# A change to a kernel

A Trainium2 kernel in raw Bass. Each change is traced through the code before it is run; then its result is given, and at the end why.

## The inputs

From the reference program:

~~~python
D_MODEL = 1024
BATCH = 1
SEQ = 1024
DEPTH = 2
DEC_BATCH = 8
DEC_SEQ = 16
PAST_LEN = 256
CHUNK = 64
HEAD_DIM = 64
D_MIX = D_MODEL
D_CONV = D_MIX // 4
CONV_WIDTH = 3
D_ATTN = D_MIX // 2
ATTN_HEADS = D_ATTN // HEAD_DIM
KV_HEADS = 2
GQA_GROUP = ATTN_HEADS // KV_HEADS
D_KV = KV_HEADS * HEAD_DIM
WINDOW = 128
WIN_CHUNKS = WINDOW // CHUNK
ROPE_DIM = HEAD_DIM // 4
ROPE_THETA = 500000.0
D_GMLP = D_MIX // 4
GMLP_HEADS = D_GMLP // HEAD_DIM
GMLP_CHUNK = 128
D_FF = 4 * D_MODEL
D_IN_PROJ = 3 * D_CONV + D_ATTN + 2 * D_KV + 2 * D_GMLP
EPS = 1e-6
kernel_name = "hymba_style_streaming_conv_swa_gmlp"
_drawn_inputs = setup_inputs
def setup_inputs(seed: int = 0) -> dict:
    key = jax.random.key(seed)
    ks = jax.random.split(key, 20)
    f32 = jnp.float32
    def nrm(k, shape, s):
        return jax.random.normal(k, shape, f32) * s
    w_buf = min(WINDOW, PAST_LEN)
    return {
        "x_prompt": nrm(ks[0], (BATCH, SEQ, D_MODEL), 1.0),
        "x_sample": nrm(ks[1], (DEC_BATCH, DEC_SEQ, D_MODEL), 1.0),
        "cache_conv": nrm(ks[2], (DEPTH, DEC_BATCH, CONV_WIDTH - 1, D_CONV), 1.0),
        "cache_k": nrm(ks[3], (DEPTH, DEC_BATCH, w_buf, KV_HEADS, HEAD_DIM), 1.0),
        "cache_v": nrm(ks[4], (DEPTH, DEC_BATCH, w_buf, KV_HEADS, HEAD_DIM), 1.0),
        "w_norm1": 1.0 + nrm(ks[5], (DEPTH, D_MODEL), 0.02),
        "w_in": nrm(ks[6], (DEPTH, D_MODEL, D_IN_PROJ), D_MODEL ** -0.5),
        "w_conv": nrm(ks[7], (DEPTH, CONV_WIDTH, D_CONV), CONV_WIDTH ** -0.5),
        "attn_sinks": nrm(ks[8], (DEPTH, ATTN_HEADS), 1.0),
        "gmlp_ln_g": 1.0 + nrm(ks[9], (DEPTH, D_GMLP), 0.02),
        "gmlp_ln_b": nrm(ks[10], (DEPTH, D_GMLP), 0.02),
        "w_spatial": nrm(ks[11], (DEPTH, GMLP_HEADS, GMLP_CHUNK, GMLP_CHUNK), GMLP_CHUNK ** -0.5),
        "b_spatial": 1.0 + nrm(ks[12], (DEPTH, GMLP_HEADS, GMLP_CHUNK), 0.1),
        "w_group_norm": 1.0 + nrm(ks[13], (DEPTH, D_MIX), 0.02),
        "w_out": nrm(ks[14], (DEPTH, D_MIX, D_MODEL), D_MIX ** -0.5),
        "w_norm2": 1.0 + nrm(ks[15], (DEPTH, D_MODEL), 0.02),
        "w_ff1": nrm(ks[16], (DEPTH, D_MODEL, D_FF), D_MODEL ** -0.5),
        "w_ff2": nrm(ks[17], (DEPTH, D_FF, D_MODEL), D_FF ** -0.5),
        "w_norm_final": 1.0 + nrm(ks[18], (D_MODEL,), 0.02),
    }
def setup_inputs(seed=0):
    import zlib
    import numpy as np
    out = dict(_drawn_inputs(seed))
    spreads = {}
    factors = {'attn_sinks': 6.944,
     'gmlp_ln_g': 21.339,
     'gmlp_ln_b': 20.396,
     'w_group_norm': 2.885,
     'w_norm2': 2.678,
     'w_norm_final': 24.488}
    for name, (base, spread) in spreads.items():
        noise = np.random.default_rng([zlib.crc32(name.encode()), seed]).standard_normal(out[name].shape)
        drawn = base * np.exp(spread * noise) if base else spread * noise
        out[name] = __import__('jax').numpy.asarray(drawn.astype(out[name].dtype))
    for name, factor in factors.items():
        out[name] = (out[name] * factor).astype(out[name].dtype)
    return out
~~~

## The kernel

This version passes the check below. Parts that the changes do not touch are left out, as marked.

~~~python
from contextlib import ExitStack
import numpy as np
import concourse.bass as bass
from concourse import mybir
F32 = mybir.dt.float32
F32R = mybir.dt.float32r
ALU = mybir.AluOpType
ACT = mybir.ActivationFunctionType
AX_X = mybir.AxisListType.X
P = 128
D = 1024
SEQ = 1024
# ... lines 13 to 24 left out
T = (SEQ + DEC_BATCH * DEC_SEQ) // P
TS = T - 1
ROWS = T * P
KD = D // P
# ... lines 29 to 36 left out
LAG = (1, 4)
U_KVG, U_U, U_CONV, U_Q, U_OUT, U_FF, U_END = 0, 8, 12, 24, 32, 48, 60
# ... lines 39 to 41 left out
HALF = 4
ORDER = ("P1", "P2", "P5", "P6", "P3", "P7", "P4")
FGROUPS = FB // HALF
STAGES = FGROUPS * len(ORDER)
OPS = HALF * STAGES
# ... lines 47 to 49 left out
PAIRS = HALF * STAGES
# ... lines 51 to 63 left out
    def __init__(self, nc, ctx, name, plan, now, by=1, primed=None):
# ... lines 65 to 67 left out
        self.now, self.by, self.n, self.seen = now, by, 0, {}
# ... lines 69 to 71 left out
    def tick(self, key=None):
        if self.now["l"] == 0:
            self.n += self.by
            self.seen[key] = self.n
        return self.sem, self.by
    def at(self, key):
        n = self.plan.get(key, self.by)
        return self.sem, self.now["l"] * self.plan.get("total", self.by) + n + self.base
# ... lines 80 to 88 left out
def program(nc, io, plan):
# ... lines 90 to 93 left out
    with ExitStack() as ctx:
        cursor = [16512]
        def place(name, shape, dt=F32, at=None):
            size = int(np.prod(shape[1:])) * 4
            if at is None:
                at = cursor[0]
                cursor[0] += (size + 15) // 16 * 16
            return nc.alloc_sbuf_tensor_at(name, shape, dt, offset=at, align_bytes=16)
# ... lines 102 to 107 left out
        base_r = cursor[0]
# ... lines 109 to 111 left out
        h_all = place("h_all", [P, 2, KD, ROWS], F32R)
# ... lines 113 to 132 left out
        cs_out = place("cs_out", [DEC_BATCH, 2, 256], at=base_n + 5120)
        cp_out = place("cp_out", [2, 256], at=base_n + 4096)
        utmp = place("utmp", [P, 2, GW], at=base_n + 8192)
        squares = place("squares", [P, D], at=base_u + 25600)
        kn = place("kn", [P, 2, P], at=base_u + 29696)
        vn = place("vn", [P, 3, 256], at=base_u + 30720)
        wnat = place("wnat", [P, 4, P], at=base_u + 33792)
        base_h = base_u - 2 * KD * ROWS * 4
        ring_all = place("ring_all", [P, 2, KD, ROWS], F32R, at=base_h)
        b_all = place("b_all", [P, 2, KD, ROWS], at=base_h)
        z_all = place("z_all", [P, 2, KD, ROWS], F32R, at=base_h)
        s1 = place("s1", [P, 2, 4, HR], F32R, at=base_n)
        s2 = place("s2", [P, 2, 4, HR], F32R, at=base_x)
        s3 = place("s3", [P, 2, 4, HR], F32R, at=base_x + 8 * HR * 4)
        s1_full = place("s1_full", [P, 2, 4, HR], at=base_n)
        s2_full = place("s2_full", [P, 2, 4, HR], at=base_x)
        s3_full = place("s3_full", [P, 2, 4, HR], at=base_x + 8 * HR * 4)
        f_rows = {"P1": h_all[:, :, 0:4, 0:HR], "P2": h_all[:, :, 4:8, 0:HR], "P4": h_all[:, :, 4:8, HR:ROWS],
                  "P3": h_all[:, :, 0:4, HR:ROWS], "P5": s1[:], "P6": s2[:], "P7": s3[:]}
        ring = [place("ring0", [P, HALF, 2, 512], F32R, at=base_n)[:],
                ring_all[:, :, 0:4, 0:512].rearrange("p h j n -> p j h n"),
                ring_all[:, :, 4:8, 0:512].rearrange("p h j n -> p j h n"),
                place("ring3", [P, HALF, 2, 512], F32R, at=base_u + 9216)[:]]
        y_rows = [b_all[:, h, k:k + 2, 0:512] for h in range(2) for k in range(0, KD, 2)]
        y_rows.append(xn[:, 0, :].rearrange("p (k n) -> p k n", k=2))
        b11 = raw[:]
        last_in = ring_all[:, 0, 4:8, HR:HR + 512].rearrange("p j (h c n) -> p j h c n", h=2, c=2)
        b21 = b_all[:, 1, 4:8, HR:HR + 512]
        b12 = b_all[:, 0, 0:4, HR:HR + 512]
        b22 = b_all[:, 1, 0:4, HR:HR + 512]
        zh = [z_all[:, 0, :, at:at + 64] for at in (512, HR + 512)]
        zl = [z_all[:, 1, :, at:at + 64] for at in (512, HR + 512)]
        part = [place(f"part{p}", [P, 512], at=base_u + 2048 * p) for p in range(HALF)]
        s_one = place("s_one", [P, 512], at=base_u + 34816)
        s_two = place("s_two", [P, 512], at=base_u + 30720)
# ... lines 168 to 173 stand in the diff
        cosb = place("cosb", [P, T, ROPE])
        sinb = place("sinb", [P, T, ROPE])
        base_l = cursor[0]
        lng = place("lng", [P, 256])
        lnb = place("lnb", [P, 256])
        sqg = place("sqg", [P, 2, P], at=base_l)
        last_op = place("last_op", [P, 2, 2, P], F32R, at=base_l)
        vmix = place("vmix", [P, P], at=base_l + 1024)
        wcT = place("wcT", [P, 2, 3])
        gcT = place("gcT", [P, KD])
        sink = place("sink", [P, 2, HEADS])
        sink1 = place("sink1", [P, 1])
        ccT = place("ccT", [P, 2, 16])
        ones = place("ones", [P, HEADS])
        nhalf = place("nhalf", [P, 4])
        rtA = place("rtA", [P, HEADS, ROPE])
        rtB = place("rtB", [P, HEADS, ROPE])
        ss = place("ss", [P, T])
        ms = place("ms", [P, T])
        rs = place("rs", [P, T])
        bst = place("bst", [P, 6])
        mv = place("mv", [P, 2, 2])
        ve = place("ve", [P, 2])
        rln = place("rln", [P, 2])
        sg = place("sg", [P, T, 4])
        rG = place("rG", [P, T, 4])
        mx = place("mx", [P, HEADS])
        sd = place("sd", [P, HEADS])
        es = place("es", [P, HEADS])
        den = place("den", [P, HEADS])
        nmx = place("nmx", [P, HEADS])
        assert cursor[0] <= 229344, cursor[0]
        ps = ctx.enter_context(nc.psum_tensor("ps", [P, 8, 512], F32))
# ... lines 207 to 210 left out
        now = {"l": 0}
# ... lines 212 to 246 left out
        pair_done, x_added, e_added = plain("pair_done"), plain("x_added"), plain("e_added")
# ... lines 248 to 262 left out
        prep_T, ws_done, kc_done, ws_zero = sig("prep_T"), sig("ws_done"), sig("kc_done"), sig("ws_zero")
# ... lines 264 to 306 left out
        def row_parts(b):
            first, second = q[:, (2 * b) % 4, :], q[:, (2 * b + 1) % 4, :]
            return {"P1": first[:, 0:512], "P2": second[:, 0:512], "P4": second[:, 512:SEQ], "P5": s_one[:],
                    "P6": s_two[:], "P3": s_one[:], "P7": first[:, 512:SEQ]}
# ... lines 311 to 323 left out
            return 1 if kind_of(n) in ROW_RAW else 2
        def raw_rows_sent(b):
            return raw_sent[b % 2], 16 * len(ROW_RAW) * (now["l"] * (FB // 2) + b // 2 + 1)
        def ring_split(n, j):
            done = (n // len(ORDER)) * len(ROW_RAW) + ROW_RAW.index(kind_of(n))
            return HALF * (now["l"] * FGROUPS * len(ROW_RAW) + done) + j + 1
        s_rows = (s1[:], s2[:], s3[:], h_all[:, :, 0:4, HR:ROWS])
        s_full = tuple(view[:, 1] for view in (s1_full, s2_full, s3_full)) + (b_all[:, 1, 0:4, HR:ROWS],)
        def quarter(b, chunk, half):
            return q[:, (2 * b + chunk) % 4, half * HR:(half + 1) * HR].rearrange("p (g n) -> p g n", g=2)
        def product_banks(kind):
            return ps[:, FBANK[kind]:FBANK[kind] + 2, 0:HG]
        def ring_landed(n):
            each = sum(ring_dmas(m) for m in range(n % 4, STAGES, 4))
            return ring_in[n % 4], 16 * (now["l"] * each + sum(ring_dmas(m) for m in range(n % 4, n + 1, 4)))
        def pair_count(n, p):
            return now["l"] * PAIRS + HALF * n + p + 1
        def kind_of(n):
            return ORDER[n % len(ORDER)]
        def sum_count(grp, which, j):
            return now["l"] * SUMS + (grp * 4 + which) * HALF + j + 1
        def pair_bank(n, p):
            return (6, 7, 4, 5, 0, 1)[(HALF * n + p) % 6]
        def final_order(layers):
            return (0, 1, 2, 3, 8, 4, 5, 6, 7) if layers == DEPTH else tuple(range(T))
        def slot_free(i, l):
            j = i - 8
            return l * (j + 1 + U_END) if j < 0 else l * UNITS + j + 1
        def raw_landed(n):
            attn = [u for u in range(U_OUT, U_OUT + 16) if (u - U_OUT) // 4 % 2]
            halves = len([u for u in attn if u <= n and u % RAW == n % RAW])
            return 16 * (now["l"] * (UNITS // RAW + 8 // RAW) + n // RAW + 1 + halves)
        def released(i):
            return w_used.count(now["l"] * UNITS + (i + 1))
# ... lines 358 to 364 stand in the diff
                return None
            part, j = (i - U_OUT) // 4 % 2, (i - U_OUT) % 4
            k = 2 + j if part else (0, 1, 6, 7)[j]
            return gcT[:, k:k + 1]
        def ids_of_w1(b):
            return U_FF + 4 * b
        def load_x(engine, tiles):
            for t in tiles:
                src = x_prompt[0, tile(t), :] if t < TS else x_sample.rearrange("b s d -> (b s) d")
                engine.dma_start(x[:, t, :], src).then_inc(x_in[t], 16)
        @block.sync
        def _(sp):
            load_x(sp, (0,))
            sp.dma_start(gN[:], w_norm1[0:1, :].broadcast_to([P, D])).then_inc(*g1_in.tick(None))
            in_rows = w_in.rearrange("l d e -> (l d) e")
            out_rows = w_out.rearrange("l d e -> (l d) e")
            in_k = w_in.rearrange("l (k p) e -> (l k) p e", p=P)
            ff1_k = w_ff1.rearrange("l (k p) e -> (l k) p e", p=P)
            def load(dst, src, signal, key=None):
                sp.dma_start(dst, src, allow_slow_non_contiguous=True).then_inc(*signal.tick(key))
            def gate_tables():
                l = now["l"]
                load(lng[:], ln_g[bass.ds(l, 1), :].broadcast_to([P, 256]), gate_in)
                load(lnb[:], ln_b[bass.ds(l, 1), :].broadcast_to([P, 256]), gate_in)
                for g in range(4):
                    load(bspT[64 * (g % 2):64 * (g % 2) + 64, g // 2, :],
                         b_spatial[l, g:g + 1, :].broadcast_to([64, P]), gate_in, "last")
                load(wnat[:], w_spatial[l].rearrange("g i j -> i g j"), gate_in, "wnat")
            def unit(n, shift, dst, src):
                l, s = now["l"], n % RAW
                if isinstance(shift, int) and n < RAW:
                    sp.wait_ge(*w_ready.count(l * (UNITS + n - RAW + 1)))
                else:
                    sp.wait_ge(*w_ready.count(l * UNITS + shift + (n - RAW + 1)))
# ... lines 399 to 402 left out
            def cols_unit(n, shift, ks, k0, c0):
                s = n % RAW
                dst = raw[:, s, :].rearrange("p (k e) -> p k e", k=4)
                unit(n, shift, dst, ks[bass.ds(k0, 4), :, bass.ds(c0, P)].rearrange("k p e -> p k e"))
            def w1_units(n, shift, f0):
                for c in range(2):
                    for hk in range(2):
                        cols_unit(n + 2 * c + hk, shift, ff1_k, now["l"] * KD + 4 * hk, f0 + c * P)
            def store_ops(b, ks):
                for k in ks:
# ... lines 413 to 438 left out
            def load_ring(n):
                grp = n // len(ORDER)
                if n >= 4:
                    sp.wait_ge(pair_done, pair_count(n - 4, HALF - 1))
# ... lines 443 to 451 left out
            def f_units(b):
# ... lines 453 to 456 left out
                for j in range(4):
                    c, hk = divmod(j, 2)
                    k0, c0 = now["l"] * KD + 4 * hk, (2 * b + c) * P
# ... lines 460 to 473 left out
            for l in range(DEPTH):
                now["l"] = l
                for k in range(KD):
                    if l == 0 and k == RAW:
                        load_x(sp, (2,))
                    unit(U_KVG + k, 0, raw[:, k % RAW, :].rearrange("p (a e) -> p a e", a=2),
# ... lines 480 to 484 left out
                sp.wait_ge(*ws_zero.at(None))
                sp.nop(nofuse=True)
                for b in range(DEC_BATCH):
                    load(wsS[16 * b:16 * b + 16, :, 16 * b:16 * b + 16], wsT[0:16, :, 0:16], diag_in, "last")
                for c in range(2):
                    for hk in range(2):
                        cols_unit(U_U + 2 * c + hk, 0, in_k, l * KD + 4 * hk, COL_U + c * P)
                for cb in range(6):
# ... lines 493 to 500 left out
                    for hk in range(2):
                        cols_unit(U_CONV + 2 * cb + hk, 0, in_k, l * KD + 4 * hk, col)
                for k in range(KD):
# ... lines 504 to 566 left out
                for grp in range(FGROUPS):
                    m = grp * len(ORDER)
                    for n in range(m + 4, m + 4 + len(ORDER)):
                        if n < STAGES:
# ... lines 571 to 582 left out
                if l + 1 < DEPTH:
                    sp.wait_ge(t_made, (l + 1) * SUMS)
                    sp.wait_ge(pair_done, pair_count(STAGES - 4, HALF - 1))
# ... lines 586 to 594 left out
        def _(pool):
# ... lines 596 to 599 left out
            nc.gpsimd.memset(nhalf[:], -0.5).then_inc(const_set, 1)
            pool.wait_ge(ident_set, 1)
            nc.gpsimd.affine_select(out=ident[:], in_=ident[:], compare_op=ALU.not_equal, fill=1.0, base=0,
                                    pattern=[[-1, P]], channel_multiplier=1).then_inc(ident_set, 1)
            def here():
                pool.nop(nofuse=True)
            def load(dst, src, signal, key=None):
                pool.dma_start(dst, src, allow_slow_non_contiguous=True).then_inc(*signal.tick(key))
            def powers():
                for t in range(T):
                    pool.wait_ge(*norm_ss.at(t))
                    here()
                    nc.gpsimd.tensor_scalar(ms[:, t:t + 1], ss[:, t:t + 1], 1.0 / D, EPS, ALU.mult,
                                            ALU.add).then_inc(*norm_ms.tick(t))
                    pool.wait_ge(*norm_ms.at(t))
                    nc.gpsimd.tensor_tensor(rs[:, t:t + 1], ms[:, t:t + 1], nhalf[:, 0:1],
                                            ALU.pow).then_inc(*norm_r.tick(t))
            def next_power(layers, k):
                t = final_order(layers)[k]
                pool.wait_ge(next_ss, layers * T + k + 1)
                here()
                nc.gpsimd.tensor_scalar(ms[:, t:t + 1], ss[:, t:t + 1], 1.0 / D, EPS, ALU.mult,
                                        ALU.add).then_inc(next_ms, 1)
                pool.wait_ge(next_ms, layers * T + k + 1)
                nc.gpsimd.tensor_tensor(rs[:, t:t + 1], ms[:, t:t + 1], nhalf[:, 0:1], ALU.pow).then_inc(next_r, 1)
            def gate_power(t):
                pool.wait_ge(*mv_done.at(t))
                here()
                nc.gpsimd.tensor_scalar(ve[:, t % 2:t % 2 + 1], mv[:, t % 2, 1:2], 1.0, EPS, ALU.mult,
                                        ALU.add).then_inc(*ve_done.tick(t))
                pool.wait_ge(*ve_done.at(t))
                nc.gpsimd.tensor_tensor(rln[:, t % 2:t % 2 + 1], ve[:, t % 2:t % 2 + 1], nhalf[:, 0:1],
                                        ALU.pow).then_inc(*rln_done.tick(t))
            pool.dma_start(cosb[:], cos_t).then_inc(const_in, 16)
# ... lines 634 to 639 stand in the diff
                    if k >= LAG[l] + 2:
                        gate_power(k - LAG[l] - 2)
                for t, ko, vo in ((TS - 1, k_p, v_p), (TS, k_s, v_s)):
                    pool.wait_ge(*k_rot.at(t))
                    here()
                    load(ko[l].rearrange("b s h d -> (b s) (h d)"), kn[:, t % 2, :], outs)
                    pool.wait_ge(*v_done.at(t))
                    here()
                    load(vo[l].rearrange("b s h d -> (b s) (h d)"), v_sb[:, t, :], outs)
                pool.wait_ge(*vn_ready.at(TS))
                here()
                load(g_s[l].rearrange("b s c -> (b s) c"), vn[:, TS % 3, :], outs, "last")
                pool.wait_ge(*mix_lo.before(TS))
                here()
                for c in range(2):
                    load(wcT[:, c, :], w_conv[l, :, c * P:(c + 1) * P].rearrange("j p -> p j"),
                         layer_in)
                    load(gcT[:, c:c + 1], w_group[bass.ds(l, 1), c * P:(c + 1) * P].rearrange("l p -> p l"), layer_in)
                    load(gcT[:, 6 + c:7 + c], w_group[bass.ds(l, 1), 768 + c * P:768 + (c + 1) * P].rearrange("l p -> p l"),
                         layer_in)
                for g in range(2):
                    load(gcT[64 * g:64 * g + 64, 2:6],
                         w_group[bass.ds(l, 1), 256 + 256 * g:512 + 256 * g].rearrange("l (h d) -> d (l h)", d=HD),
                         layer_in)
                load(sink[:, 0, :], sinks[bass.ds(l, 1), :].broadcast_to([P, HEADS]), layer_in)
                for b in range(DEC_BATCH):
                    load(sink1[16 * b:16 * b + 16, :],
                         sinks[bass.ds(l, 1), b:b + 1].broadcast_to([16, 1]), layer_in, "last")
                pool.wait_ge(*zst_out.at(1))
                here()
                load(conv_p[l].rearrange("b j c -> (b j) c"), cp_out[:], conv_sent)
                load(conv_s[l], cs_out[:], conv_sent, "last")
                for t in range(T):
# ... lines 673 to 679 left out
                if l == DEPTH - 1:
                    pool.wait_ge(pair_done, pair_count(STAGES - 4, HALF - 1))
# ... lines 682 to 688 left out
        def _(act):
            def split(ids, cols=512):
                for i in ids:
                    l, n = now["l"], i
                    act.wait_ge(raw_in[n % RAW], raw_landed(n))
                    act.wait_ge(*w_used.count(slot_free(i, l)))
                    if l > 0 and i < 8:
                        act.wait_ge(pair_done, l * PAIRS - (HALF if i < 4 else 0))
                    gain = gain_of(i)
                    if gain is None:
                        nc.scalar.activation(wh[:, i % 8, 0:cols], raw[:, n % RAW, 0:cols],
                                             ACT.Copy).then_inc(w_hi_done, 1)
                    else:
                        act.wait_ge(*layer_in.at("last"))
                        nc.scalar.activation(wh[:, i % 8, :], raw[:, n % RAW, :], ACT.Copy,
                                             scale=gain).then_inc(w_hi_done, 1)
# ... lines 705 to 709 left out
            def next_sum(layers, t):
# ... lines 711 to 713 left out
                elif t < HALF:
                    act.wait_ge(x_added, (layers - 1) * PAIRS + HALF * (STAGES - 3) + t + 1)
                    act.wait_ge(pair_done, layers * PAIRS - 3 * HALF)
                elif t < TS:
                    act.wait_ge(x_added, (layers - 1) * PAIRS + HALF * (STAGES - 1) + t - HALF + 1)
# ... lines 719 to 747 left out
            def rows_kept(c):
# ... lines 749 to 753 left out
                elif l > 0:
                    act.wait_ge(x_added, l * PAIRS)
                    act.wait_ge(pair_done, l * PAIRS)
# ... lines 757 to 763 left out
            def rows_high(b, ks):
                l = now["l"]
                parts = row_parts(b)
                for k in ks:
# ... lines 768 to 772 left out
            def last_high(b):
                act.wait_ge(last_sent, 16 * (now["l"] * FB + b))
                act.wait_ge(q_done, now["l"] * CHUNKS + 2 * b + 2)
                first = (2 * b) % 4
                nc.scalar.activation(last_op[:, 0], q[:, first:first + 2, SEQ:], ACT.Copy).then_inc(last_hi, 1)
            def op_high(n):
                half, kind, grp, l = n % 2, kind_of(n), n // len(ORDER), now["l"]
                if n >= 2:
                    act.wait_ge(pair_done, pair_count(n - 2, HALF - 1))
# ... lines 782 to 792 left out
            def z_high(grp, js):
                act.wait_ge(b_in["b12"], 16 * (now["l"] * FGROUPS + grp + 1))
                act.wait_ge(z_used, 2 * (now["l"] * FGROUPS + grp) + js[0] // 2)
                for j in js:
                    nc.scalar.activation(zh[j % 2], b12[:, j, :].rearrange("p (a n) -> p a n", a=KD),
# ... lines 798 to 835 left out
            def copy_part(n, p):
                grp = n // len(ORDER)
                if n == 0:
                    act.wait_ge(*raw_rows_sent(FB - 2))
                    act.wait_ge(row_lo, row_count(FB - 2, len(ROW_OPS) - 1))
                    act.wait_ge(last_lo, now["l"] * FB + FB - 1)
                act.wait_ge(pair_done, pair_count(n, p))
                if grp > 0:
                    act.wait_ge(x_added, pair_count(n - 2, p))
                nc.scalar.activation(part[p][:], ps[:, pair_bank(n, p), :], ACT.Copy).then_inc(part_set, 1)
            now["l"] = 0
            load_x(act, (1,))
            act.wait_ge(const_set, 1)
            nc.scalar.activation(es[:], ones[:], ACT.Gelu).then_inc(tables_in, 1)
            next_sum(0, 0)
            load_x(act, range(3, T))
            split((0, 1))
            next_sum(0, 1)
            split((2, 3))
            def conv_bank(cb, g):
                return ps[:, (0, 4)[cb % 2] + g, 0:GW]
            def key_rows(t):
                act.wait_ge(*(kvg_full.at(t) if t < TS else released(U_KVG + 7)))
                if t >= 2:
                    act.wait_ge(*kT_full.at(t - 2))
                bank = ps[:, 4 + t % 2, :]
                nc.scalar.activation(kn[:, t % 2, :], bank[:, 0:P], ACT.Copy).then_inc(*kn_raw.tick(t))
                nc.scalar.activation(v_sb[:, t, :], bank[:, P:2 * P], ACT.Copy).then_inc(*v_done.tick(t))
            def gate_rows(t):
                if t >= 3:
                    act.wait_ge(*mixed_full.at(t - 3))
                nc.scalar.activation(vn[:, t % 3, :], ps[:, 4 + t % 2, 256:512], ACT.Gelu).then_inc(*vg_done.tick(t))
            def keys_turned(t):
                act.wait_ge(*kT_full.at(t))
# ... lines 870 to 875 stand in the diff
                                     ACT.Copy).then_inc(*ws_done.tick("act"))
            def u_gelu(c, g):
                n = GROUPS * c + g
                act.wait_ge(*(u_full.at((c, g)) if g < GROUPS - 1 else released(U_U + 2 * c + 1)))
                if n == 0:
                    act.wait_ge(*xn_ready.at((1, TS)))
                if n >= 2:
                    act.wait_ge(*ygT_done.at(divmod(n - 2, GROUPS)))
                nc.scalar.activation(utmp[:, n % 2, :], ps[:, 4 * c + g, 0:GW], ACT.Gelu).then_inc(*u_raw.tick((c, g)))
            for l in range(DEPTH):
                now["l"] = l
                ahead = 2 if l == 0 else HALF
                if l > 0:
                    act.wait_ge(op_lo, l * OPS)
                    act.wait_ge(pair_done, l * PAIRS - HALF)
                for t in range(T + LAG[l]):
                    split(early_splits(l, t))
                    if t < T:
                        norm_high(1, t)
                    if t + ahead < T:
                        next_sum(l, t + ahead)
                    i = t - LAG[l]
                    if i == TS:
                        split(range(U_U, U_U + 4))
                    if i >= 0:
                        key_rows(i)
                        gate_rows(i)
                    if i == 0:
                        mixers()
                    if i >= 1:
                        keys_turned(i - 1)
                split(range(U_CONV, U_CONV + 4))
                keys_turned(TS)
                for g in range(GROUPS):
# ... lines 910 to 1102 left out
                for n in range(1, STAGES - 1):
# ... lines 1104 to 1122 left out
        def _(dve):
# ... lines 1124 to 1137 left out
            def split(ids, cols=512):
                for i in ids:
                    lo_unit(i, i % 8, now["l"] * UNITS + i + 1, cols, gain_of(i))
# ... lines 1141 to 1266 left out
            def final_rows(k):
# ... lines 1268 to 1271 left out
                if k == 0:
                    dve.wait_ge(pair_done, pair_count(STAGES - 2, HALF - 1))
                V.scalar_tensor_tensor(y_rows[k], x[:, t, :].rearrange("p (k n) -> p k n", k=2), rs[:, t:t + 1],
                                       gN[:].rearrange("p (k n) -> p k n", k=2), ALU.mult, ALU.mult).then_inc(fin_y, 1)
            def rows_sum(b, which):
                l = now["l"]
                first, second = q[:, (2 * b) % 4, :], q[:, (2 * b + 1) % 4, :]
                done = (l * FB + b) * 4
                if which == 1:
# ... lines 1281 to 1283 left out
                    ins = V.tensor_tensor(s_one[:], first[:, 512:SEQ], second[:, 512:SEQ], ALU.add)
                elif which == 2:
                    dve.wait_ge(row_sums, done + 1)
                    ins = V.tensor_tensor(first[:, 512:SEQ], first[:, 0:512], first[:, 512:SEQ], ALU.subtract)
                elif which == 3:
                    dve.wait_ge(row_sums, done + 1)
                    ins = V.tensor_tensor(s_two[:], s_one[:], first[:, 0:512], ALU.subtract)
# ... lines 1291 to 1295 left out
            def rows_low(b, ks):
                parts = row_parts(b)
                for k in ks:
# ... lines 1299 to 1302 left out
            def last_low(b):
                dve.wait_ge(last_hi, now["l"] * FB + b + 1)
                first = (2 * b) % 4
                V.tensor_tensor(last_op[:, 1], q[:, first:first + 2, SEQ:], last_op[:, 0].bitcast(F32),
# ... lines 1307 to 1337 left out
            def s_make(which, pair):
# ... lines 1339 to 1346 left out
                elif which == 1:
                    dve.wait_ge(x_saved, 16 * T * (now["l"] + 1))
                    dve.wait_ge(s_raw, now["l"] * 8 + pair + 1)
                    first = s_full[0][:, 2 * pair:2 * pair + 2, :]
                    link(V.tensor_tensor(out, first, rows(0, 0, 0), ALU.subtract))
# ... lines 1352 to 1430 left out
            def z_low(grp, j):
                dve.wait_ge(z_hi_done, (now["l"] * FGROUPS + grp) * HALF + j + 1)
                V.tensor_tensor(zl[j % 2], b12[:, j, :].rearrange("p (a n) -> p a n", a=KD), zh[j % 2].bitcast(F32),
                                ALU.subtract).then_inc(z_lo_done, 1)
            def add_pair(n, p):
                kind, grp = kind_of(n), n // len(ORDER)
                dve.wait_ge(pair_done, pair_count(n, p))
# ... lines 1438 to 1441 left out
                if n >= 1:
                    dve.wait_ge(x_added, pair_count(n - 1, p))
# ... lines 1444 to 1465 left out
                ins.then_inc(x_added, 1)
# ... lines 1467 to 1474 left out
            for l in range(DEPTH):
                now["l"] = l
                def gate_moments(t):
                    dve.wait_ge(*vg_done.at(t))
                    link(V.bn_stats(bst[:], vn[:, t % 3, :]))
                    dve.nop(nofuse=True)
                    V.bn_aggr(mv[:, t % 2, :], bst[:]).then_inc(*mv_done.tick(t))
                    dve.wait_ge(*mv_done.at(t))
                def gate_norm(t):
                    row = vn[:, t % 3, :]
                    if t == 0:
                        dve.wait_ge(*gate_in.at("last"))
                    dve.wait_ge(*rln_done.at(t))
                    link(V.scalar_tensor_tensor(row, row, mv[:, t % 2, 0:1], lng[:], ALU.subtract, ALU.mult))
                    V.scalar_tensor_tensor(row, row, rln[:, t % 2:t % 2 + 1], lnb[:], ALU.mult,
                                           ALU.add).then_inc(*vn_ready.tick(t))
                def mix_out(t):
                    dve.wait_ge(*mixed_full.at(t))
                    if t < TS:
                        ins = V.tensor_tensor(ygT[:, :, tile(t)], ps[:, 7, 0:256].rearrange("p (c n) -> p c n", c=2),
                                              bspT[:], ALU.add)
                    else:
                        ins = V.tensor_tensor(ygT[:, :, tile(t)].rearrange("p c (b q) -> p c b q", b=DEC_BATCH),
                                              ps[:, 7, 0:256].rearrange("p (c b q) -> p c b q", c=2, b=DEC_BATCH),
                                              bspT[:, :, 0:DEC_SEQ].unsqueeze(2).broadcast_to([P, 2, DEC_BATCH, DEC_SEQ]),
                                              ALU.add)
                    ins.then_inc(*mixed_out.tick(t))
                def u_gate(c, g):
                    cols = slice(g * GW, (g + 1) * GW)
                    dve.wait_ge(*u_raw.at((c, g)))
                    dve.wait_ge(*mixed_out.at(3 * g + 2))
                    V.tensor_tensor(ygT[:, c, cols], utmp[:, (GROUPS * c + g) % 2, :], ygT[:, c, cols],
                                    ALU.mult).then_inc(*ygT_done.tick((c, g)))
                if l == 0:
# ... lines 1509 to 1514 stand in the diff
                        now["l"] = l - 1
                        add_pair(STAGES - 1, t)
# ... lines 1517 to 1528 stand in the diff
                    if i >= 3:
                        mix_out(i - 3)
                    if i == TS:
                        split(range(U_U, U_U + 4))
                    if i >= 0:
                        if i == 0:
                            dve.wait_ge(const_in, 32)
                        dve.wait_ge(*kn_raw.at(i))
                        rotate(kn[:, i % 2, :], 2, i, k_rot)
                        gate_moments(i)
                split(range(U_CONV, U_CONV + 4))
                gate_norm(TS)
                mix_out(TS - 2)
                u_gate(0, 0)
                mix_out(TS - 1)
                u_gate(0, 1)
                mix_out(TS)
                u_gate(0, 2)
                split(range(U_CONV + 4, U_CONV + 6))
                for g in range(GROUPS):
                    u_gate(1, g)
                split(range(U_CONV + 6, U_CONV + 8))
                conv_z(0)
                split(range(U_CONV + 8, U_CONV + 10))
                conv_taps(0)
                split(range(U_CONV + 10, U_CONV + 12))
                conv_gate(0)
                split(range(U_Q, U_Q + 4))
                conv_z(1)
                split(range(U_Q + 4, U_Q + 6))
                conv_taps(1)
                conv_gate(1)
                split(range(U_Q + 6, U_Q + 8))
# ... lines 1562 to 1724 left out
                for n in range(1, STAGES - 1):
# ... lines 1726 to 1748 left out
                    if l + 1 < DEPTH and n == STAGES - 2:
# ... lines 1750 to 1758 left out
            add_pair(STAGES - 1, 0)
            final_rows(1)
            final_rows(2)
            add_pair(STAGES - 1, 1)
            final_rows(3)
            final_rows(4)
            add_pair(STAGES - 1, 2)
            final_rows(5)
            add_pair(STAGES - 1, 3)
# ... lines 1768 to 1771 left out
        def _(pe):
            def product(out, sh, sl, mh, ml, first, last):
                pe.matmul(out, sh, mh, start=first, stop=False)
# ... lines 1775 to 1778 left out
            def rows_by_cols(out, t, first_id, ks, cols=512, sum_of=None, at=None):
                sum_of = sum_of or ks
                for n, k in enumerate(ks):
                    i = first_id + (k if at is None else at + n)
                    if t == 0:
                        unit_ready(i)
                    s = i % 8
                    ins = product(out, hTh[:, k, tile(t)], hTl[:, k, tile(t)], wh[:, s, 0:cols], wl[:, s, 0:cols],
                                  k == sum_of[0], k == sum_of[-1])
                    if t == TS:
                        ins.then_inc(w_used.sem, 1)
                return ins
            def cols_by_rows(out, g, first_id, ks=range(KD)):
                for k in ks:
# ... lines 1793 to 1796 left out
                    ins = product(out, wh[:, i % 8, w0:w0 + P], wl[:, i % 8, w0:w0 + P],
                                  hTh[:, k, g * GW:(g + 1) * GW], hTl[:, k, g * GW:(g + 1) * GW],
                                  k == 0, k == KD - 1)
# ... lines 1800 to 1802 left out
            def norm_turn(w, t):
                pe.wait_ge(*xn_ready.at((w, t)))
                if t >= 2:
                    pe.wait_ge(*norm_lo.at((w, t - 2, 1)))
                for k in range(KD):
                    bank = norm_banks(w, t)[k // 4]
                    ins = pe.transpose(ps[:, bank, (k % 4) * P:(k % 4 + 1) * P], xn[:, t % 2, tile(k)], ident[:])
                ins.then_inc(*norm_T.tick((w, t)))
# ... lines 1811 to 1839 left out
            def spatial_mix(t):
                w = wsT if t < TS else wsS
                if t == 0:
                    pe.wait_ge(*ws_done.at("act"))
                    pe.wait_ge(*ws_zero.at(None))
                else:
                    pe.wait_ge(*mixed_out.at(t - 1))
                if t == TS:
                    pe.wait_ge(*diag_in.at("last"))
                pe.wait_ge(*vn_ready.at(t))
                for g in range(4):
                    rows, c = slice(64 * (g % 2), 64 * (g % 2) + 64), g // 2
                    ins = pe.matmul(ps[rows, 7, c * P:(c + 1) * P], vn[:, t % 3, g * HD:(g + 1) * HD], w[:, g, :],
                                    start=True, stop=True)
                ins.then_inc(*mixed_full.tick(t))
# ... lines 1855 to 1954 left out
            def side_rows(n, t):
                if n == 0:
                    pe.wait_ge(*mix_lo.at(t))
                for part, (grp, ks) in enumerate(((0, (0, 1)), (2, (6, 7)))):
                    ins = rows_by_cols(out_bank(n, t, grp), t, U_OUT + 8 * n, ks, at=2 * part)
                    if t < TS:
                        ins.then_inc(*out_full.tick((n, t, grp)))
            def attn_rows(n, t):
                ins = rows_by_cols(out_bank(n, t, 1), t, U_OUT + 8 * n + 4, (2, 3, 4, 5), at=0)
# ... lines 1964 to 1975 left out
            def ff1_by_depth(b):
                l, i0 = now["l"], ids_of_w1(b)
                for k in range(KD):
                    for cc in range(2):
# ... lines 1980 to 1983 left out
                        for g in range(GROUPS):
# ... lines 1985 to 1987 left out
                            ins = product(ps[:, 3 * cc + g, 0:GW], wh[:, i % 8, w0:w0 + P], wl[:, i % 8, w0:w0 + P],
                                          hTh[:, k, cols], hTl[:, k, cols], k == 0, k == KD - 1)
                            if k == KD - 1 and g < GROUPS - 1:
# ... lines 1991 to 2020 left out
            def z_rows(grp, js):
# ... lines 2022 to 2024 left out
                for j in js:
                    pe.wait_ge(z_lo_done, (now["l"] * FGROUPS + grp) * HALF + j + 1)
                    ins = product(ps[:, 3, :].rearrange("p (a n) -> p a n", a=KD), last_in[:, j, 0, 0, :],
# ... lines 2028 to 2049 left out
                        s = HALF * half + j
                        product(ps[:, 3, :], last_in[:, j, 0, 1, :], last_in[:, j, 1, 1, :], wh[:, s, :], wl[:, s, :], False,
                                j == HALF - 1)
            def pair_product(n, p):
                kind, half = kind_of(n), n % 2
                if p == HALF - 1:
                    eighth_rows(n)
                if p == 1 and kind == "P2":
                    z_rows(n // len(ORDER), (0, 1))
                r = HALF * n + p
                if r >= 6:
                    pe.wait_ge(x_added, pair_count(0, 0) + r - 6)
                elif r in (0, 2, 4):
                    pe.wait_ge(f_acc, acc_count(FB - 1, ("U3", "U4", "C12")[r // 2]))
                for j in range(HALF):
                    if p == 0:
                        if kind_of(n) in ROW_RAW:
                            pe.wait_ge(ring_lo, ring_split(n, j))
                        elif j == 0:
                            pe.wait_ge(*ring_landed(n))
                        pe.wait_ge(op_lo, op_count(n, j))
                    s = HALF * half + j
                    f = ring[n % 4]
                    ins = product(ps[:, pair_bank(n, p), :], f[:, j, 0, tile(p)], f[:, j, 1, tile(p)],
                                  wh[:, s, :], wl[:, s, :], j == 0, j == HALF - 1)
                ins.then_inc(pair_done, 1)
            pe.wait_ge(ident_set, 2)
            pe.wait_ge(const_set, 2)
            for l in range(DEPTH):
                now["l"] = l
                def keys_turn(t):
                    pe.wait_ge(*k_rot.at(t))
                    if t >= 1:
                        pe.wait_ge(*kT_done.at(t - 1))
# ... lines 2084 to 2111 stand in the diff
                            ins = pe.transpose(ps[:, 7, g * P:(g + 1) * P], wnat[:, g, :], ident[:])
                        ins.then_inc(*prep_T.tick("ws"))
                    if i >= 1:
                        keys_turn(i - 1)
                for g in range(GROUPS):
                    u_cols(0, g)
                    if g == 0:
                        keys_turn(TS)
                    spatial_mix(TS - 2 + g)
                for g in range(GROUPS):
                    u_cols(1, g)
                for cb in range(6):
                    for g in range(GROUPS):
                        conv_cols(cb, g)
                        if cb == 1 and g == 0:
                            pe.wait_ge(*mid_in.at("last"))
                            pe.wait_ge(*mixed_out.at(TS))
                            pe.nop(nofuse=True)
                            for c in range(2):
                                ins = pe.transpose(ps[:, 7, 16 * c:16 * c + 16], ccin[0:16, c * P:(c + 1) * P],
                                                   ident[0:16, 0:16])
                            ins.then_inc(*cc_T.tick())
                            for b in range(4):
                                ins = pe.transpose(ps[:, 3, b * P:(b + 1) * P], kc[:, b, :], ident[:])
                            ins.then_inc(*prep_T.tick("kc"))
                        if cb == 5 and g == 0:
                            pe.wait_ge(*z_done.at((1, 0)))
                            rows_by_cols(ps[:, 0, :], 0, U_Q, range(0, 4), sum_of=range(KD))
                    if cb == 2:
                        conv_state(0)
                conv_state(1)
                rows_by_cols(ps[:, 0, :], 0, U_Q, range(4, 6), sum_of=range(KD))
                pe.wait_ge(*z_done.at((1, 1)))
                rows_by_cols(ps[:, 1, :], 1, U_Q, range(0, 4), sum_of=range(KD))
                rows_by_cols(ps[:, 0, :], 0, U_Q, range(6, KD), sum_of=range(KD)).then_inc(*q_full.tick(0))
                for i in range(T):
                    if i >= 1:
# ... lines 2149 to 2151 left out
                        ins = rows_by_cols(ps[:, 1 if i == 1 else 0, :], i, U_Q,
                                           list(range(KD) if i >= 2 else range(KD // 2, KD)), sum_of=range(KD))
# ... lines 2154 to 2188 left out
                for t in range(T + 2):
# ... lines 2190 to 2198 left out
                    if t >= 2:
                        norm_turn(2, t - 2)
# ... lines 2201 to 2210 left out
                for n in range(STAGES - 1):
                    for p in range(HALF):
                        pair_product(n, p)
            for p in range(HALF):
                pair_product(STAGES - 1, p)
# ... lines 2216 to 2247 left out
~~~

## The check

Each version is built for the chip and then run in the instruction-level simulator with its race detector on. The run must end, and the outputs must be finite and agree with the reference within bounds. A version can fail by a data race, a semaphore race, a deadlock, NaN or inf, wrong values, a read of memory that it has not written, or a refusal by the build. The simulator fills memory that was never written with NaN and refuses most reads of bytes that still belong to an earlier tile.

## Change 1, to the kernel above

~~~diff
--- before.py
+++ after.py
@@ -168,6 +168,7 @@
         kcT = place("kcT", [P, 512], at=base_r)
         wsT = place("wsT", [P, 4, P], at=base_r + 2048)
         wsS = place("wsS", [P, 4, P], at=base_r + 4096)
+        ws_both = place("ws_both", [P, 8, P], at=base_r + 2048)
         vs = place("vs", [KEYS_S, DEC_BATCH, P], at=base_r + 2048)
         bspT = place("bspT", [P, 2, P], at=base_r)
         ident = place("ident", [P, P])
@@ -358,7 +359,7 @@
         def early_splits(l, t):
             return ({1: (4, 5, 6, 7)} if l == 0 else {1: (0,), 2: (1,), 3: (2, 3), 4: (4, 5, 6, 7)}).get(t, ())
         def norm_banks(w, t):
-            first = (0, 2)[t % 2] if w == 1 else (6, 4)[t % 2]
+            first = (0, 2)[(t + now["l"]) % 2] if w == 1 else (6, 4)[t % 2]
             return first, first + 1
         def gain_of(i):
             if not U_OUT <= i < U_OUT + 16:
@@ -634,6 +635,9 @@
             pool.dma_start(sinb[:], sin_t).then_inc(const_in, 16)
             for l in range(DEPTH):
                 now["l"] = l
+                if l > 0:
+                    pool.wait_ge(pair_done, (l - 1) * PAIRS + HALF * (STAGES - 4) + HALF)
+                nc.gpsimd.memset(ws_both[:], 0.0).then_inc(*ws_zero.tick())
                 for k in range(T + LAG[l] + 2):
                     if k < T:
                         next_power(l, k)
@@ -870,6 +874,7 @@
                 nc.scalar.activation(kT[:, tile(t)], ps[:, 6, 0:P], ACT.Copy).then_inc(*kT_done.tick(t))
             def mixers():
                 act.wait_ge(*prep_T.at("ws"))
+                act.wait_ge(*ws_zero.at(None))
                 bank = ps[:, 7, :].rearrange("p (g n) -> p g n", g=4)
                 nc.scalar.activation(wsT[0:64], bank[0:64], ACT.Copy).then_inc(*ws_done.tick("a"))
                 nc.scalar.activation(wsT[64:128, :, 64:128], bank[64:128, :, 64:128],
@@ -1509,6 +1514,8 @@
                     normalise(1, 0)
                     split((0, 1))
                 for t in range(T + LAG[l]):
+                    if l > 0 and t == HALF:
+                        split(early_splits(l, t))
                     if t + 1 < T:
                         normalise(1, t + 1)
                     if l > 0 and t < HALF:
@@ -1517,12 +1524,10 @@
                         now["l"] = l
                     if l == 0 and t == 0:
                         split((2, 3))
-                    split(early_splits(l, t))
+                    if l == 0 or t < HALF:
+                        split(early_splits(l, t))
                     if t < T:
                         norm_low(1, t)
-                    if t == 0:
-                        V.memset(wsT[64:128, :, 0:64], 0.0)
-                        V.memset(wsS[:], 0.0).then_inc(*ws_zero.tick())
                     i = t - LAG[l]
                     if i >= 1:
                         gate_norm(i - 1)
@@ -2084,28 +2089,36 @@
                     pe.transpose(ps[:, 6, 0:P], kn[:, t % 2, :], ident[:]).then_inc(*kT_full.tick(t))
                 for t in range(T + LAG[l]):
                     if l > 0 and t == 0:
-                        pe.wait_ge(x_added, l * PAIRS - 2 * HALF)
                         pe.wait_ge(e_added, l * 2 * FGROUPS)
+                    if l > 0 and t == 1:
+                        pe.wait_ge(x_added, l * PAIRS - HALF)
+                    i = t - LAG[l]
+                    if t < T and (l == 0 or t < HALF):
+                        norm_turn(1, t)
                     if l > 0 and t < HALF:
                         now["l"] = l - 1
                         pair_product(STAGES - 1, t)
                         now["l"] = l
-                    if l > 0 and t == HALF:
-                        pe.wait_ge(x_added, l * PAIRS)
-                    if l > 0 and t == 0:
-                        pe.wait_ge(x_added, l * PAIRS - HALF)
-                    if t < T:
-                        norm_turn(1, t)
-                    i = t - LAG[l]
-                    if i >= 3:
+                    if l == 0 and i >= 3:
                         spatial_mix(i - 3)
                     if i >= 0:
+                        if l > 0 and i == 0:
+                            pe.wait_ge(x_added, l * PAIRS)
                         pe.wait_ge(*norm_lo.at((1, i, 1)))
                         if i >= 2:
                             pe.wait_ge(*vg_done.at(i - 2))
-                        ins = rows_by_cols(ps[:, 4 + i % 2, :], i, U_KVG, list(range(KD)))
+                        ks = list(range(KD))
+                        if l > 0 and i == 0:
+                            rows_by_cols(ps[:, 4 + i % 2, :], i, U_KVG, ks[0:4], sum_of=ks)
+                            norm_turn(1, t)
+                            ks = ks[4:]
+                        ins = rows_by_cols(ps[:, 4 + i % 2, :], i, U_KVG, ks, sum_of=range(KD))
                         if i < TS:
                             ins.then_inc(*kvg_full.tick(i))
+                    if l > 0 and i >= 3:
+                        spatial_mix(i - 3)
+                    if l > 0 and HALF < t < T:
+                        norm_turn(1, t)
                     if i == 0:
                         pe.wait_ge(*gate_in.at("wnat"))
                         for g in range(4):
~~~

### Trace

1. Hunks in order.
- Placement: `ws_both` [P, 8, P] is placed at base_r+2048.
- `norm_banks`: for w == 1 the bank parity becomes `(t + now["l"]) % 2`.
- Pool: a wait on `pair_done`, then a memset of `ws_both` that ticks `ws_zero`, now at the head of each layer.
- ACT `mixers`: gains a wait on `ws_zero`.
- DVE: for l=1, t=4 the split of units 4..7 moves ahead of `normalise(1, 5)`; the two memsets are gone.
- PE: x_added waits change. For l=1, `norm_turn` goes before `pair_product` for t<4, inside the K loop at t=4, and after `spatial_mix` for t=5..8. For l=1, `spatial_mix` moves after the rows of iteration i.

2. Sizes. `wsT` takes 4·128·4 = 2048 B at base_r+2048 and `wsS` the next 2048 B. `ws_both` takes 8·128·4 = 4096 B, exactly both. `bspT` (1024 B) and `kcT` (2048 B) end at base_r+2048, so neither is touched. The cursor does not move. The operand is fp32 in SBUF, which GpSimd may write.

3. Does the wider memset erase what ACT writes? ACT writes `wsT[0:64]` and `wsT[64:128, :, 64:128]`, both now inside the memset. The added `act.wait_ge(*ws_zero.at(None))` precedes both. SP waits for `ws_zero` before the diagonal loads. PE waits for it in `spatial_mix(0)`, and for `diag_in` at TS. The lower-left corner of wsT and the off-diagonal of wsS stay zero. The one tick per layer remains one tick, so `at(None)` is 1 in layer 0 and 2 in layer 1.

4. Is the region free when Pool writes it in layer 1? The wait is `(l - 1) * PAIRS + HALF * (STAGES - 4) + HALF`. The weight blocks and printed counts fit FB=16, FGROUPS=4, STAGES=28, PAIRS=112, giving 0+96+4 = 100: stage 24 complete. The layer-0 readers of wsT, wsS and vs are PE matmuls ahead of those pairs, and SP's diagonal loads out of wsT, whose `diag_in` PE has waited for; PE matmuls complete in program order. How far base_r lies above base_n, and so whether what is placed at base_n reaches it during the feed-forward, stands in lines left out. The printed rings and row operands start at base_n, base_h, base_u, base_x and base_l; `ring0` and `s1` start at base_n. If the area shares q, `copy_part` at n=0 waits for the even blocks' row sends and the row splits, and pair results of stage 2 onward need x_added, hence that copy. No printed access contradicts 100. In layer 0 the memset comes first, before any use.

5. Can Pool's new wait stall the norm? The next thing Pool does is `next_power(1, 0)`, whose sum on ACT itself waits for x_added 101 and pair_done 100. Nothing needed for pair 100 comes from Pool's layer-1 code. Closed.

6. Bank parity. In layer 1, t=0 gives banks 2,3 and t=1 gives 0,1; t=8 gives 2,3. The `norm_turn` calls run with now["l"] = 1: PE calls it before lowering `now`, and DVE restores `now["l"] = l` before `norm_low`. ACT has l=1 in its loop. All three agree.

7. Who held those banks? `pair_bank` for stage 26 (104 % 6 = 2) gives 4,5,0,1; stage 27 (108 % 6 = 0) gives 6,7,4,5. Turn 0 writes 2,3. No pair uses these; bank 3 holds the z and eighth rows, released by `e_added` ≥ 8, which is still waited for at t=0. Could `eighth_rows(27)` write bank 3 later, at p=3? All 8 e_added ticks are demanded before any pair of stage 27, so it can owe none of them. Turn 1 writes 0,1 after x_added ≥ 108, i.e. after every add of stage 26. The removed x_added ≥ 104 at t=0 guarded no bank that t=0 now writes; pairs 108..111 wait inside for 103, 104, 105, 106.

8. Layer-1 start by hand. PE t=0: turn 0, pair (27,0). Turn 0 needs `xn_ready(1,0)`. The DVE line that makes it for layer 1 is left out, yet the loop starts with `normalise(1, 1)`, so it precedes. Tiles 0..3 need x only through stage 25 (`next_sum` waits 101+t), so no circle through pair 27. DVE t=0: normalise 1, add (27,0), low 0. PE t=1: x_added 108, turn 1, pair (27,1). PE t=2: turn 2 needs `norm_lo(1,0,1)`, which DVE does after add (27,0), whose pair PE already issued. PE t=3 repeats this with low 1 and pair (27,1). ACT t=0 needs x_added 109 for sum 4, given by DVE t=0. All proceed.

9. t=4. PE waits x_added 112 before writing bank 4; DVE gave the last at t=3. Rows k=0..3 use units 0..3, split at t=1..3. Then turn 4 writes 2,3 after low 2, with xn 4 made at DVE t=3. Then k=4..7 needs units 4..7: ACT splits them after pair_done 112, DVE at the start of t=4. Neither split waits for turn 4. The accumulation in bank 4 has start at k=0 and stop at k=7 through `sum_of`; the transposes between them write other banks, and the Trainium skill's PSUM page limits the clearing of has_written to the bank written. The group is intact. `wnat` transposes then write bank 7 after x_added 112.

10. Does the late turn form a cycle at t=7 (i=3)? PE: rows 3 need low 3 and `vg_done(1)`; `spatial_mix(0)` needs `vn_ready(0)`, made by `gate_norm(0)` at DVE t=5; then turn 7. DVE at t=7 holds in low 7 for turn 7, then does `mix_out(0)`. At t=8, `spatial_mix(1)` needs `mixed_out(0)` (DVE t=7) and vn 1 (DVE t=6), both reached before low 8. ACT's `gate_rows(3)` needs `mixed_full(0)`, issued before turn 7. Pool's gate 0 at k=6 needs moments 0 from DVE t=4, and power 7 is first used at DVE t=6. No circle.

11. Are all turns made once and in order? 0..3, 4 at i=0, then 5..8 by `HALF < t < T`; layer 0 has all nine by `l == 0`. The cumulative counts keep their order. At t=9..12 only rows, mixes and `keys_turn` remain. `u_cols(0, ...)` reuses banks 0..2 after rows 8 waited for `norm_lo(1,8,1)`, the last DVE read of either pair, so the swapped parity leaves nothing open.

12. DVE split at t=4: old position removed by `l == 0 or t < HALF`, so it is issued once. Its counterpart on ACT comes first in ACT's t=4, dependent only on raw data and pair_done 112, already produced by PE t=3.

13. Weighing: no printed line shows a fault. The riskiest access is Pool's layer-1 memset of `ws_both`, ordered by the wait for pair_done 100 and, towards ACT, by the new `ws_zero` wait; how far base_r lies above base_n is not printed, so some doubt remains about a race there. The next risk is turn 0 in banks 2,3, closed by the `e_added` wait. The forecast is a pass.

Verdict before the run: it passes the check (chance of passing: 86 in 100).

### Result

The version read memory that it had not written, or went out of bounds.

~~~text
RuntimeError: Attempt to read data for sbuf tensor wsT_97 (id: 54) accessed memory that's potentially conflicting with
  - ws_both_99 (line 101, 
~~~

## Trying a fix

The message, cut after "(line 101,", refuses a read through `wsT` (`wsT_97`, id 54) because of `ws_both_99`; line 101 is the allocation call of `place`. The change clears both matrices through `ws_both`, another tensor at base_r+2048. ACT then rewrites only `wsT[0:64]` and `wsT[64:128, :, 64:128]` under `wsT`. The corner `wsT[64:128, :, 0:64]` keeps `ws_both` as its last writer, yet `spatial_mix` reads all of `w[:, g, :]`. Equal addresses and a semaphore do not hand those bytes to `wsT`. The off-diagonal part of `wsS` has the same slip: SP loads only its diagonal blocks. The line at fault is the memset of `ws_both[:]`. Pool has to write each tensor under the name its readers use, with completion of both writes covered by `ws_zero`. Changing the memset mends both reads; changing the readers would leave ACT's and SP's parts under other names.

~~~diff
--- before.py
+++ after.py
@@ -169,5 +169,4 @@
         wsT = place("wsT", [P, 4, P], at=base_r + 2048)
         wsS = place("wsS", [P, 4, P], at=base_r + 4096)
-        ws_both = place("ws_both", [P, 8, P], at=base_r + 2048)
         vs = place("vs", [KEYS_S, DEC_BATCH, P], at=base_r + 2048)
         bspT = place("bspT", [P, 2, P], at=base_r)
@@ -638,5 +637,6 @@
                 if l > 0:
                     pool.wait_ge(pair_done, (l - 1) * PAIRS + HALF * (STAGES - 4) + HALF)
-                nc.gpsimd.memset(ws_both[:], 0.0).then_inc(*ws_zero.tick())
+                nc.gpsimd.memset(wsT[:], 0.0).then_inc(*ws_zero.tick())
+                nc.gpsimd.memset(wsS[:], 0.0).then_inc(*ws_zero.tick())
                 for k in range(T + LAG[l] + 2):
                     if k < T:
~~~

Every byte of `wsT` and `wsS` is now last written under its own name, so both forms of the refused read close. Each memset ticks `ws_zero`; the planned total should become two, giving waits for 2 and 4, though the planning lines are left out. The same 4096 bytes are cleared after the same wait for pair 100. A race with left-out users of base_r, or a fault in the reordered norm turns, could still have been hidden. A pass is more likely. Chance of passing: 82 in 100.

The patched version passed the check.

The run confirms that clearing each tensor under its own name satisfies the check; the patched version was not run on a chip. The patch only quiets the check, since the same zeros reach the same bytes. It gives up the single wide memset. "Pool has to write each tensor" is too strong: before the change, `V.memset` on DVE did it. The waits for 2 and 4 rested on left-out planning lines.

## Why change 1 failed

The check, as stated, refuses most reads of bytes that still belong to an earlier tile; ownership follows the tensor that wrote them last, not the address. Before the change, `V.memset(wsT[64:128, :, 0:64], 0.0)` and `V.memset(wsS[:], 0.0)` wrote under the readers' own names. Only the checker objects: the code puts zeros at the very bytes read, and `ws_zero` orders ACT, SP and PE after the memset.

The trace in hindsight. Step 3 went wrong. It wrote "The lower-left corner of wsT and the off-diagonal of wsS stay zero", which is true of the bytes, and closed there. It assumed that a read through one tensor may take what a write through another left. Step 2 had just established that `ws_both` covers exactly the bytes of `wsT` and `wsS`, yet it asked only about overlap with `bspT` and `kcT`. Setting the two ACT writes beside the full-width read `w[:, g, :]` would have shown 64 partitions by 64 columns per head that no write named `wsT` reaches.

Step 13 then ranked the layer-1 memset's ordering as the main risk, whereas the fault needs no second layer and no race. Its "no printed line shows a fault" is false, since the placements, the memset, the two ACT writes and the read in `spatial_mix` are all printed.

Step 2 has one harmless slip: `bspT` takes 1024 B from base_r and ends at base_r+1024; only `kcT` ends at base_r+2048. Step 12's "dependent only on raw data and pair_done 112" is also false but harmless: ACT's `split` waits on `w_used` too, and for units 4 to 7 of layer 1 that wait asks for layer-0 releases. Steps 6, 7, 9 and 10, which decide the reordering, hold. The patched version keeps that reordering and the wait for pair 100, and passed with them, though no run tested either alone.

To carry over. When a change writes memory through a separately placed tensor laid over others, list for each name that is read afterwards the bytes its readers take and check that each was last written under that name. Right values at the right address do not satisfy this simulator.
